# A change to a kernel

A Trainium2 kernel in Tile for eight cores. Each change is traced through the code before it is run; then its result is given, and at the end why.

## The inputs

From the reference program:

~~~python
D_MODEL = 1024
BATCH = 1
SEQ = 512
DEPTH = 1
ML_HEADS = 4
ML_HEAD_DIM = 128
ML_WIDTH = ML_HEADS * ML_HEAD_DIM
ML_CHUNK = 128
CONV_WIDTH = 4
ATT_Q_HEADS = 8
ATT_KV_HEADS = 2
ATT_HEAD_DIM = 64
ATT_WIDTH = ATT_Q_HEADS * ATT_HEAD_DIM
ATT_KV_WIDTH = ATT_KV_HEADS * ATT_HEAD_DIM
WINDOW = 128
ROPE_THETA = 10000.0
D_MIX = ML_WIDTH + ATT_WIDTH
COL_SIZES = (2 * ML_WIDTH, ML_WIDTH, ML_WIDTH, ML_HEADS, ML_HEADS, ATT_WIDTH, ATT_KV_WIDTH, ATT_KV_WIDTH)
SPLIT_POINTS = tuple(sum(COL_SIZES[:i + 1]) for i in range(len(COL_SIZES) - 1))
D_IN_PROJ = sum(COL_SIZES)
N_GROUPS = 4
EXPERTS_PER_GROUP = 8
N_EXPERTS = N_GROUPS * EXPERTS_PER_GROUP
TOP_K_INNER = 2
D_EXPERT = 256
LN_EPS = 1e-5
ALPHA = (2.0 * DEPTH) ** 0.25
BETA = (8.0 * DEPTH) ** -0.25
kernel_name = "hymba_mlstm_swa_hiermoe_deepnorm"
~~~

The reference program's inputs, by name, type and shape, before any split over the cores:

~~~text
x: bfloat16 [1, 512, 1024]
w_in: bfloat16 [1, 1024, 2824]
conv_w: bfloat16 [1, 4, 1024]
conv_b: bfloat16 [1, 1024]
mlstm_gate_bias: bfloat16 [1, 2, 4]
mlstm_norm_w: bfloat16 [1, 512]
attn_sinks: bfloat16 [1, 8]
w_out: bfloat16 [1, 1024, 1024]
ln1_w: bfloat16 [1, 1024]
ln1_b: bfloat16 [1, 1024]
w_group_router: bfloat16 [1, 1024, 4]
b_group_router: bfloat16 [1, 4]
w_expert_router: bfloat16 [1, 1024, 32]
b_expert_router: bfloat16 [1, 32]
w_exp_gate: bfloat16 [1, 32, 1024, 256]
w_exp_up: bfloat16 [1, 32, 1024, 256]
w_exp_down: bfloat16 [1, 32, 256, 1024]
ln2_w: bfloat16 [1, 1024]
ln2_b: bfloat16 [1, 1024]
~~~

## The kernel

This version passes the check below. Parts that the changes do not touch are left out, as marked.

~~~python
import math
import ml_dtypes
import numpy as np
import concourse.bass as bass
from concourse import mybir
from concourse.libnrt import PhysicalAddress
from concourse.replica_groups import get_dma_mask_from_physical, logical_to_physical_core_id
AL = mybir.AluOpType
AF = mybir.ActivationFunctionType
BF = mybir.dt.bfloat16
F32 = mybir.dt.float32
ALPHA = 2.0 ** 0.25
EPS = 1e-5
CAP = 64
EXT = 32
GROUPS = [list(range(8))]
def input_shard_spec():
    e = ("core_a", "core_b", "hbm")
    return {
        "w_exp_gate": (None, e, None, None),
        "w_exp_up": (None, e, None, None),
        "w_exp_down": (None, e, None, None),
    }
def _constants():
    ident = np.eye(128, dtype=np.float32)
    rot = np.zeros((128, 128), np.float32)
    for m in range(128):
        if m % 64 < 32:
            rot[m + 32, m] = -1.0
        else:
            rot[m - 32, m] = 1.0
    k, m = np.meshgrid(np.arange(128), np.arange(128), indexing="ij")
    strict = (k < m).astype(np.float32)
    fold = np.zeros((128, 4, 64), np.float32)
    for s in range(4):
        for p in range(16):
            fold[p::16, s, 16 * s + p] = 1.0
    cb = np.concatenate([ident, rot, strict, np.ones((128, 128), np.float32), fold.reshape(128, 256), np.repeat(np.eye(128, 4, dtype=np.float32), 64, 1)], 1)
    pair = 0.5 * (k % 64 == m % 64)
    iota = np.tile(np.arange(CAP, dtype=np.float32)[None] + 1, (128, 1))
    tie = np.tile(0.125 * (np.arange(32, dtype=np.float32) % 4)[None], (128, 1))
    quad = 0.25 * (k % 32 == m % 32)
    cf = np.concatenate([ident, (k <= m).astype(np.float32), pair, iota, iota + CAP, tie, quad], 1).astype(np.float32)
    hd = np.arange(128) % 32
    inv = (10000.0 ** (-np.arange(32, dtype=np.float32) / np.float32(32))).astype(np.float32)[hd]
# ... lines 46 to 52 left out
    for c in range(8):
        ok = band & (64 * c - 128 + j >= 0)
        am[c] = np.tile(np.where(ok, 0.0, -1e9), (2, 1))
# ... lines 56 to 65 left out
def kernel(tc, ins, outs):
# ... lines 67 to 73 left out
    ):
        n_names = [0]
        def T(shape, dt=BF, name=None, tag=None):
            n_names[0] += 1
            tag = tag or name or f"t{n_names[0]}"
            return sb.tile(shape, dt, name=f"{tag}_{n_names[0]}", tag=tag)
        def PS(shape=(128, 512), dt=F32, name=None):
            n_names[0] += 1
            return pp.tile(list(shape), dt, name=name or f"p{n_names[0]}", tag="bank")
        V, S, G, P = nc.vector, nc.scalar, nc.gpsimd, nc.tensor
# ... lines 84 to 88 left out
        D = nc.sync
        D.dma_start(out=x_sb[:, 0], in_=ins["x"][0, 0:128, :])
        S.dma_start(out=cb[:, 0:128], in_=cb_d[:, 0:128])
# ... lines 92 to 95 left out
        jj = pid % 2
        ident, rotm, strict, ones_b = (cb[:, 128 * q : 128 * q + 128] for q in range(4))
        fold = cb[:, 512:768].rearrange("p (s m) -> p s m", s=4)
        identf, utri, pairm = (cf[:, 128 * q : 128 * q + 128] for q in range(3))
        tie, quadm = cf[:, 512:544], cf[:, 544:672]
        W = ins["w_in"][0].rearrange("(k p) n -> p k n", p=128)
        wgt = T([128, 8, 8], BF, "wgt")
        wA = T([128, 8, 768], BF, "wA")
        wv = T([128, 8, 130], BF, "wv")
        wk = T([128, 8, 128], BF, "wk")
# ... lines 106 to 119 left out
        D.dma_start(out=wq[:], in_=W[:, :, bass.ds(hh * 128, 128)])
        D.dma_start(out=wA[:, :, 0:512], in_=W[:, :, 2056:2568])
        D.dma_start(out=wA[:, :, 512:768], in_=W[:, :, 2568:2824])
        D.dma_start(out=cf[:, 0:256], in_=cf_d[:, 0:256])
        D.dma_start(out=cb[:, 128:256], in_=cb_d[:, 128:256])
# ... lines 125 to 132 left out
        WO = ins["w_out"][0]
# ... lines 134 to 145 left out
        V.memset(lnrow[:], 0.0)
        for q, nm in enumerate(("ln1_w", "ln1_b", "ln2_w", "ln2_b")):
            G.dma_start(out=lnrow[q : q + 1, :], in_=ins[nm][:, :])
        wg = T([128, 4, 8, 256], BF, "wg")
# ... lines 150 to 152 left out
        for e in range(4):
            for k in (slice(0, 4), slice(4, 8)) if e == 1 else (slice(0, 8),):
                eld.append(D.dma_start(out=wg[:, e, k], in_=ins["w_exp_gate"][0, e].rearrange("(k p) n -> p k n", p=128)[:, k]))
            eld.append(D.dma_start(out=wu[:, e], in_=ins["w_exp_up"][0, e].rearrange("(k p) n -> p k n", p=128)))
# ... lines 157 to 186 left out
        def warm(n, cols=512):
            if n == 0:
                return
            pf = PS()
            for _ in range(n):
                P.matmul(pf[:, 0:cols], lhsT=fill[:, 0:128], rhs=fill[:, 0:cols], start=True, stop=True, skip_group_check=True)
        def fills(bank, n):
            for _ in range(n):
                P.matmul(bank[:, 384:512], lhsT=fill[:, 0:128], rhs=fill[:, 0:128], start=True, stop=True, skip_group_check=True)
        warm(5)
        for c in range(4):
            pt = PS((128, 8, 128), BF)
            for k in range(8):
                P.transpose(pt[:, k, :], x_sb[:, c, 128 * k : 128 * k + 128], ident)
            dst = xT[:, :, 128 + 128 * c : 256 + 128 * c]
            V.tensor_copy(dst[:, 0:5], pt[:, 0:5])
            S.copy(dst[:, 5:8], pt[:, 5:8])
        iob = T([128, 2, CAP], BF, "iob")
        V.tensor_copy(iob[:], cf[:, 384:512].rearrange("p (a c) -> p a c", a=2))
        xw = T([128, 8, 192], BF, "xw")
        xq = T([128, 8, 4, 68], BF, "xq")
        V.tensor_copy(
            xq[:], xT[:, :, bass.ds(jj * 64 + 124, 512)].rearrange("p k (i t) -> p k i t", t=128)[:, :, :, 0:68]
        )
        V.tensor_copy(xw[:], xT[:, :, bass.ds(pid * 64, 192)])
        warm(2)
        V.tensor_copy(wv[:, :, 128], wgt[:, :, bass.ds(hh, 1)].squeeze(2))
# ... lines 214 to 217 left out
        for c2 in range(2):
            pv = PS((128, 2, 130))
            for q in range(2):
                c = 2 * c2 + q
                for k in range(8):
                    P.matmul(
# ... lines 224 to 226 left out
                        start=(k == 0),
                        stop=False,
                        skip_group_check=True,
                    )
                P.matmul(pv[:, q, 128:130], lhsT=ones_r[:, 0:128], rhs=gb[:], start=False, stop=True, skip_group_check=True)
            V.tensor_copy(gates[:, 2 * c2 : 2 * c2 + 2, :], pv[:, :, 128:130])
            S.copy(vaug[:, 2 * c2 : 2 * c2 + 2, 0:128], pv[:, :, 0:128])
        gi, gf = gates[:, :, 0], gates[:, :, 1]
        ga = T([128, 4], F32, "ga")
# ... lines 236 to 244 left out
        pr = PS((128, 16), BF)
        P.transpose(pr[:, 0:10], rows[:, :], ident[0:10, 0:10])
        ccol = T([128, 10], F32, "ccol")
        V.tensor_copy(ccol[:], pr[:, 0:10])
        nwh = T([128, 1], F32, "nwh")
        V.tensor_scalar_mul(nwh[:], ccol[:, 8:9], 0.5 / ALPHA)
        diag = T([128, 4, 128], BF, "diag")
        for q in range(4):
            G.tensor_scalar_mul(diag[:, q], ident, ccol[:, q : q + 1])
        wr = T([128, 8, 36], BF, "wr")
        brow = T([1, 36], BF, "brow")
        G.dma_start(out=wr[:, :, 0:4], in_=ins["w_group_router"][0].rearrange("(k p) n -> p k n", p=128))
        G.dma_start(out=wr[:, :, 4:36], in_=ins["w_expert_router"][0].rearrange("(k p) n -> p k n", p=128))
        G.dma_start(out=brow[:, 0:4], in_=ins["b_group_router"][:, :])
        G.dma_start(out=brow[:, 4:36], in_=ins["b_expert_router"][:, :])
        pk = PS()
        for k in range(8):
            P.matmul(pk[:], lhsT=wk[:, k, :], rhs=xT[:, k, 128:640], start=(k == 0), stop=(k == 7))
        V.tensor_copy(ukp[:, 4:516], pk[:])
        pq = PS((128, 4, 68))
        for k in range(8):
            P.matmul(pq[:], lhsT=wq[:, k, :], rhs=xq[:, k], start=(k == 0), stop=(k == 7))
        uq = T([128, 4, 68], BF, "uq")
        V.tensor_copy(uq[:], pq[:])
        kc = T([128, 512], F32, "kc", tag="esb")
        S.activation(kc[:], ukp[:, 1:513], AF.Identity, bias=ccol[:, 9:10], scale=ccol[:, 4:5])
        for t in range(1, 4):
            V.scalar_tensor_tensor(kc[:], ukp[:, 1 + t : 513 + t], ccol[:, 4 + t : 5 + t], kc[:], AL.mult, AL.add)
        kT = T([128, 512], BF, "kT")
        tk = T([128, 512], F32, "tk")
        tk_op = S.activation(tk[:], kc[:], AF.Tanh, scale=0.5)
        S.activation(tk[:], tk[:], AF.Identity, bias=1.0)
        G.tensor_tensor(kT[:], tk[:], kc[:], AL.mult)
        pqk = PS((128, 448))
        for p in range(4):
            for k in range(8):
                for u in range(2):
                    o = 256 * u + 64 * p
                    P.matmul(
                        pqk[64 * u : 64 * u + 64, 64 * p : 64 * p + 64],
                        lhsT=wA[:, k, o : o + 64],
                        rhs=xw[:, k, 128:192],
                        start=(k == 0),
                        stop=(k == 7),
                        skip_group_check=True,
                        tile_position=(0, 64 * u),
                    )
        for k in range(8):
            P.matmul(pqk[:, 256:448], lhsT=wA[:, k, 512:640], rhs=xw[:, k, :], start=(k == 0), stop=(k == 7), skip_group_check=True)
        pb = PS((128, 4))
        P.matmul(pb[:], lhsT=utri, rhs=lf[:], start=True, stop=False, skip_group_check=True)
        P.matmul(pb[:, 1:4], lhsT=onesf[:], rhs=lfs[:, 0:3], start=False, stop=True, skip_group_check=True)
        bsb = T([128, 4], F32, "bsb")
        g4 = T([128, 4], F32, "g4")
        gbias = T([128, 4], F32, "gbias")
        V.tensor_tensor(g4[:], gi, pb[:], AL.subtract)
        V.tensor_scalar_mul(bsb[:], pb[:], -1.0)
        LC = math.log(0.25 * 128.0 ** -0.5)
        V.tensor_scalar_add(gbias[:], g4[:], LC)
        qk = T([128, 448], BF, "qk")
        qk_op = S.copy(qk[:], pqk[:])
        order = mybir.DependencyInfo(mybir.DependencyClass.NoSync, mybir.DependencyReason.SCHED_ONLY)
        tc.add_manual_dep(tk_op.ins, qk_op.ins.name, order, reason="the rotation waits for the other")
        warm(2)
        prot = PS((128, 448))
        P.matmul(prot[:], lhsT=rotm, rhs=qk[:], start=True, stop=True)
        pgr = PS((1, 512))
        for c in range(4):
            P.transpose(pgr[:, 128 * c : 128 * c + 128], g4[:, c : c + 1], identf)
        selj = T([128, 64], F32, "selj")
        V.tensor_copy(selj[:], identf[:, bass.ds(jj * 64, 64)])
        mrow = T([1, 512], F32, "mrow")
        mrow_op = V.tensor_tensor_scan(mrow[:], pgr[:], zrow[:], 0.0, AL.max, AL.max)
        nmq = T([1, 4, 64], BF, "nmq")
        mrow4 = mrow[:].rearrange("o (i t) -> o i t", t=128)
        nmq_op = V.tensor_scalar_mul(nmq[:], mrow4[:, :, bass.ds(jj * 64, 64)], -1.0)
        r1 = T([128, 448], BF, "r1")
        r2 = T([128, 448], BF, "r2")
        qkr = T([128, 448], BF, "qkr")
        def rope_mul(out, src, tab):
            t3 = cs[:, tab, 128:192].unsqueeze(1).to_broadcast([128, 4, 64])
            V.tensor_tensor(out[:, 0:256].rearrange("p (q t) -> p q t", t=64), src[:, 0:256].rearrange("p (q t) -> p q t", t=64), t3, AL.mult)
            V.tensor_tensor(out[:, 256:448], src[:, 256:448], cs[:, tab, :], AL.mult)
        rope_mul(r1, qk, 0)
        rope_mul(r2, prot, 1)
        qkr_op = V.tensor_tensor(qkr[:], r1[:], r2[:], AL.add)
        tc.add_manual_dep(mrow_op.ins, qkr_op.ins.name, order, reason="the attention scores wait for the other")
        pqc = PS((128, 4, 64))
        for t in range(4):
            P.matmul(pqc[:], lhsT=diag[:, t], rhs=uq[:, :, 1 + t : 65 + t], start=(t == 0), stop=False)
        P.matmul(pqc[:], lhsT=cbias[:], rhs=ones_r[:, 0:256], start=False, stop=True)
        qT = T([128, 4, 64], BF, "qT")
        tq = T([128, 4, 64], F32, "tq")
        S.activation(tq[:], pqc[:], AF.Tanh, scale=0.5)
        qT_op = V.scalar_tensor_tensor(qT[:], tq[:], 1.0, pqc[:], AL.add, AL.mult)
        pab = [PS(), PS()]
        pa = [b[:, 0:384].rearrange("p (a t) -> p a t", a=2) for b in pab]
        for b in pa:
            P.matmul(b, lhsT=ident, rhs=amask.unsqueeze(1).to_broadcast([128, 2, 192]), start=True, stop=False, skip_group_check=True)
        segs = [(0, 0, 256), (0, 256, 192), (1, 0, 128), (1, 128, 64)]
        pE = [PS(), PS()]
        for b in pE:
            P.matmul(b[:, 0:448], lhsT=fill[:, 0:128], rhs=fill[:, 0:448], start=True, stop=False, skip_group_check=True)
        for c, (bk, o, n) in enumerate(segs):
            P.matmul(pE[bk][:, o : o + 64], lhsT=ident, rhs=cmask, start=False, stop=False, skip_group_check=True)
        for p in range(4):
            for u in range(2):
                r = slice(64 * u, 64 * u + 64)
                P.matmul(pa[p // 2][r, p % 2], lhsT=qkr[r, 64 * p : 64 * p + 64], rhs=qkr[r, 256:448], start=False, stop=True, skip_group_check=True, tile_position=(64 * u, 64 * u))
        esb = T([128, 2, 448], F32, "esb")
        for c, (bk, o, n) in enumerate(segs):
            P.matmul(pE[bk][:, o : o + n], lhsT=ones_r[:, 0:128], rhs=nmq[:, c:4, :], start=False, stop=True, skip_group_check=True)
        pav = PS((128, 2, 128))
        for k in range(8):
            P.matmul(pav[:, 0], lhsT=xw[:, k, 0:128], rhs=wA[:, k, 640:768], start=(k == 0), stop=(k == 7), skip_group_check=True)
        for k in range(8):
            P.matmul(pav[0:64, 1], lhsT=xw[:, k, 128:192], rhs=wA[:, k, 640:768], start=(k == 0), stop=(k == 7), skip_group_check=True)
        av = T([128, 2, 128], BF, "av")
        S.copy(av[:, 0], pav[:, 0])
        S.copy(av[0:64, 1], pav[0:64, 1])
        for c, (bk, o, n) in enumerate(segs):
            S.activation(esb[:, bk, o : o + n], pE[bk][:, o : o + n], AF.Exp, bias=gbias[:, c : c + 1])
        sink8 = T([128, 4], F32, "sink8")
        V.tensor_scalar_mul(sink8[:], sink[:], 8.0)
        mx = T([128, 4], F32, "mx")
        for b in range(2):
            mx_op = V.reduce_max(mx[:, 2 * b : 2 * b + 2], pa[b], mybir.AxisListType.X)
            if b == 0:
                tc.add_manual_dep(mx_op.ins, nmq_op.ins.name, order, reason="the decay weights wait for the other")
        V.tensor_max(mx[:], mx[:], sink8[:])
        tc.add_manual_dep(qT_op.ins, mx_op.ins.name, order, reason="the exponentials wait for the other")
        nmx = T([128, 4], F32, "nmx")
        V.tensor_scalar_mul(nmx[:], mx[:], -0.125)
        esk = T([128, 4], F32, "esk")
        esk_op = V.tensor_tensor(esk[:], nmx[:], sink[:], AL.add)
        pS = [PS(), PS()]
        wsb = T([128, 2, 448], BF, "wsb")
        for c, (bk, o, n) in enumerate(segs):
            P.matmul(pS[bk][:, o : o + n], lhsT=kT[:, 128 * c : 128 * c + 128], rhs=qT[:, c:4, :], start=True, stop=True, skip_group_check=True)
        w0_op = V.tensor_tensor(wsb[:, 0, 0:448], esb[:, 0, 0:448], pS[0][:, 0:448], AL.mult)
        tc.add_manual_dep(w0_op.ins, esk_op.ins.name, order, reason="the exponentials are waited for")
        wsb_op = V.tensor_tensor(wsb[:, 1, 0:192], esb[:, 1, 0:192], pS[1][:, 0:192], AL.mult)
        pog = PS((128, 4, 64))
        for k in range(8):
            P.matmul(pog[:], lhsT=wo[:, k, :], rhs=xq[:, k, :, 4:68], start=(k == 0), stop=(k == 7))
        og = T([128, 4, 64], F32, "og")
        S.activation(og[:], pog[:], AF.Tanh, scale=0.5)
        og_op = V.tensor_scalar(og[:], og[:], 1.0, nwh[:], AL.add, AL.mult)
        tc.add_manual_dep(og_op.ins, wsb_op.ins.name, order, reason="the weights are waited for")
        S.activation(esk[:], esk[:], AF.Exp)
        V.tensor_scalar_mul(esk[:], esk[:], ALPHA)
        pr_sb = T([128, 4, 192], BF, "pr_sb")
        ssum = T([128, 4], F32, "ssum")
        pm = pE[1][:, 448:450]
        for u in range(2):
            P.matmul(
                pm[64 * u : 64 * u + 64, :],
                lhsT=selj[:],
                rhs=bsb[:].rearrange("p (i u) -> p u i", u=2)[:, u],
                start=True,
                stop=False,
                skip_group_check=True,
                tile_position=(0, 64 * u),
            )
        for ip in range(2):
            P.matmul(pm[:, ip : ip + 1], lhsT=nmq[:, 2 * ip : 2 * ip + 2, :], rhs=ones_r[:, 0:1], start=False, stop=True, skip_group_check=True)
        em = T([128, 2], F32, "em")
        em_op = S.activation(em[:], pm, AF.Exp)
        for p in range(4):
            e_op = S.activation(pr_sb[:, p], pa[p // 2][:, p % 2], AF.Exp, bias=nmx[:, p : p + 1], scale=0.125, accum_out=ssum[:, p : p + 1])
            if p == 2:
                tc.add_manual_dep(e_op.ins, em_op.ins.name, order, reason="the denominators are waited for")
        pn = PS((128, 2, 129))
        for i in range(4):
            r = slice(64 * (i % 2), 64 * (i % 2) + 64)
            for c in range(i + 1):
                bk, o, n = segs[c]
                P.matmul(
                    pn[r, i // 2],
                    lhsT=wsb[:, bk, o + 64 * (i - c) : o + 64 * (i - c) + 64],
                    rhs=vaug[:, c, :],
                    start=(c == 0),
                    stop=(c == i),
                    skip_group_check=True,
                    tile_position=(0, 64 * (i % 2)),
                )
        rcv = T([128, 8, 64], BF, "rcv")
        with tc.collective(replica_groups=GROUPS, shared_outs=[rcv[:]], sems=1) as cc:
            plc = PS((128, 8, 4), BF)
            for k in range(8):
                P.transpose(plc[:, k], lnrow[0:4, 128 * k : 128 * k + 128], ident[0:4, 0:4])
            lnc = T([128, 8, 4], F32, "lnc")
            S.copy(lnc[:], plc[:])
            st6 = T([128, 2, 6], F32, "st6")
            mv = T([128, 2, 2], F32, "mv")
            dd = T([128, 2], F32, "dd")
            V.scalar_tensor_tensor(dd[:], pn[:, :, 128], -1.0, em[:], AL.mult, AL.max)
            V.bn_stats(st6[:, 0], pn[:, 0, 0:128])
            V.tensor_tensor(dd[:], dd[:], pn[:, :, 128], AL.max)
            V.bn_stats(st6[:, 1], pn[:, 1, 0:128])
            V.scalar_tensor_tensor(dd[:], dd[:], EPS, dd[:], AL.mult, AL.mult)
            for ip in range(2):
                V.bn_aggr(mv[:, ip], st6[:, ip])
            V.tensor_tensor(dd[:], dd[:], mv[:, :, 1], AL.add)
            rr = T([128, 2], F32, "rr")
            G.tensor_tensor(rr[:], dd[:], mhalf[:], AL.pow)
            wrs = T([128, 2, 8, 36], F32, "wrs", tag="esb")
            for u in range(2):
                G.tensor_tensor(wrs[:, u], wr[:], lnc[:, :, u : u + 1].to_broadcast([128, 8, 36]), AL.mult)
            V.scalar_tensor_tensor(ssum[:], ssum[:], ALPHA, esk[:], AL.mult, AL.add)
            rs = T([128, 4], F32, "rs")
            V.reciprocal(rs[:], ssum[:])
            prn = T([128, 4, 192], BF, "prn")
            for p in range(4):
                p_op = V.tensor_scalar_mul(prn[:, p], pr_sb[:, p], rs[:, p : p + 1])
            hb = T([128, 2, 128], BF, "hb")
            for ip in range(2):
                h_op = V.tensor_scalar(hb[:, ip], pn[:, ip, 0:128], mv[:, ip, 0:1], rr[:, ip : ip + 1], AL.subtract, AL.mult)
                tc.add_manual_dep(h_op.ins, p_op.ins.name, order, reason="the probabilities fill the wait for the norm")
            lnp = T([128, 2, 512], BF, "lnp")
            lnq = T([128, 2, 256], BF, "lnq")
            for q in range(4):
                pl_ = PS()
                w_ = 64 if q < 2 else 32
                for n in range(128 // w_):
                    P.matmul(
                        pl_[w_ * n : w_ * n + w_, 0 : 8 * w_],
                        lhsT=cb[:, 768 + 64 * q : 768 + 64 * q + w_],
                        rhs=lnrow[:, 8 * w_ * n : 8 * w_ * n + 8 * w_],
                        start=True,
                        stop=True,
                        skip_group_check=True,
                        tile_position=(0, w_ * n),
                    )
                S.copy(lnp[:, q] if q < 2 else lnq[:, q - 2], pl_[:, 0 : 8 * w_])
            pt1 = PS((128, 4, 128), BF)
            pt2 = PS((64, 4, 128), BF)
            pht = PS((128, 4, 64), BF)
            warm(2)
            for p in range(4):
                P.transpose(pt1[:, p], prn[:, p, 0:128], ident)
                P.transpose(pt2[:, p], prn[:, p, 128:192], ident)
            for ip in range(2):
                P.transpose(pht[:, 2 * ip : 2 * ip + 2, :], hb[:, ip], ident)
            snd4 = snd[:].rearrange("p (i j) t -> p i j t", j=2)
            snd_op = V.tensor_tensor(snd4[:, :, bass.ds(jj, 1), :].squeeze(2), pht[:], og[:], AL.mult)
            (sem,) = cc.sems
            inc = cc.remote_dma_broadcast_einops(rcv[:], snd[:], remote_sem=sem, rearrange="R p S f -> S p R f")
            cc.wait_inc(sem, inc, acquire=[rcv[:]])
        xg = T([128, 4, 1024], BF, "xg")
        cg, mg = T([128, 4, 32], BF, "cg"), T([128, 4, 32], BF, "mg")
        with tc.collective(replica_groups=GROUPS, shared_outs=[xg[:], cg[:], mg[:]], sems=5) as cc:
            ptA = T([128, 4, 128], BF, "ptA")
            ptB = T([64, 4, 128], BF, "ptB")
            V.tensor_copy(ptA[:], pt1[:])
            S.copy(ptB[:], pt2[:])
            py = PS()
            P.matmul(py[:], lhsT=ident, rhs=xo[:], start=True, stop=False, skip_group_check=True)
            po = PS((128, 4, 64))
            rs2 = [slice(64 * u, 64 * u + 64) for u in range(2)]
            for u, r in enumerate(rs2):
                P.matmul(po[r], lhsT=av[:, 0, r], rhs=ptA[:, :, r], start=True, stop=False, skip_group_check=True, tile_position=(0, 64 * u))
            for u, r in enumerate(rs2):
                P.matmul(po[r], lhsT=av[0:64, 1, r], rhs=ptB[:, :, r], start=False, stop=True, skip_group_check=True, tile_position=(0, 64 * u))
            aT = T([128, 4, 64], BF, "aT")
            aT_op = V.tensor_copy(aT[:], po[:])
            def oproj(k, f, first, last):
                for n in range(2):
                    P.matmul(
                        py[64 * n : 64 * n + 64, :],
                        lhsT=f,
                        rhs=wout[:, k, 512 * n : 512 * n + 512],
                        start=first,
                        stop=last,
                        skip_group_check=True,
                        tile_position=(0, 64 * n),
                    )
            for q in range(4):
                oproj(4 + q, aT[:, q], False, False)
            mT = T([128, 4, 64], BF, "mT")
            rc4 = rcv[:].rearrange("p (h j) t -> p h j t", j=2)
            mT_op = V.tensor_tensor(mT[:], rc4[:, :, 0, :], rc4[:, :, 1, :], AL.add)
            for q in range(4):
                oproj(q, mT[:, q], False, q == 3)
            def norm_stats(psum, m4):
                s6 = T([128, 6], F32, "s6")
                first = V.bn_stats(s6[:], psum)
                V.bn_aggr(m4[:, 0:2], s6[:])
                last = V.scalar_tensor_tensor(m4[:, 4:6], m4[:, 0:4:2], m4[:, 0:1], m4[:, 1:4:2], AL.mult, AL.add)
                return m4, first, last
            def norm_scale(psum, m4, mean, w, tag):
                mu = PS((128, 6))
                P.matmul(mu[:], lhsT=onesf[0:1, :], rhs=epsr[:], start=True, stop=False)
                P.matmul(mu[:], lhsT=mean, rhs=m4, start=False, stop=True)
                v = T([128, 1], F32, "v")
                V.tensor_scalar(v[:], mu[:, 0:1], mu[:, 5:6], mu[:, 4:5], AL.mult, AL.add)
                rs_ = T([128, 1], F32, "rs_")
                G.tensor_tensor(rs_[:], v[:], mhalf[:, 0:1], AL.pow)
                a = T([128, w.shape[-1]], F32, "a", tag=tag)
                V.scalar_tensor_tensor(a[:], psum, mu[:, 0:1], w, AL.subtract, AL.mult)
                return mu, rs_, a
            def norm_apply(scaled, b, out):
                return V.scalar_tensor_tensor(out, scaled[2][:], scaled[1][:], b, AL.mult, AL.add)
            wrh = T([128, 2, 8, 36], BF, "wrh", tag="wsb")
            w_op = V.tensor_copy(wrh[:, 0], wrs[:, 0])
            tc.add_manual_dep(w_op.ins, aT_op.ins.name, order, reason="the out projection waits for the other")
            w_op = V.tensor_tensor(wrh[:, 1], wrs[:, 0], wrh[:, 0], AL.subtract)
            tc.add_manual_dep(w_op.ins, mT_op.ins.name, order, reason="the out projection waits for the other")
            wsum = T([128, 2, 36], F32, "wsum")
            s_op = V.reduce_sum(wsum[:], wrs[:].rearrange("p u k n -> p u n k"), mybir.AxisListType.X)
            tc.add_manual_dep(s_op.ins, mT_op.ins.name, order, reason="the out projection waits for the other")
            m4 = norm_stats(py[:], m4s[:, 0])[0]
            zb = T([128, 512], BF, "zb", tag="r1")
            S.copy(zb[:], py[:])
            pc = PS((64, 2, 36))
            P.matmul(pc[:], lhsT=onesf[:, 0:64], rhs=wsum[:], start=True, stop=False, skip_group_check=True)
            P.matmul(pc[:, 1], lhsT=ones_r[:, 0:64], rhs=brow[:], start=False, stop=True, skip_group_check=True)
            warm(3)
            cwb = T([64, 2, 36], F32, "cwb")
            S.copy(cwb[:], pc[:])
            x1 = T([128, 512], BF, "x1")
            sc = norm_scale(py[:], m4, pairm, lnp[:, 0], "tk")
            px = PS((128, 4, 128), BF)
            for t in range(4):
                P.transpose(px[:, t], zb[:, 128 * t : 128 * t + 128], ident)
            zT = T([128, 4, 128], BF, "zT", tag="r2")
            S.copy(zT[:], px[:])
            pl = PS((64, 36))
            L = T([64, 36], F32, "L")
            for n in range(2):
                for t in range(4):
                    for u in range(2):
                        P.matmul(
                            pl[:],
                            lhsT=zT[:, t, 64 * n : 64 * n + 64],
                            rhs=wrh[:, u, 4 * n + t, :],
                            start=(n == 0 and t == 0 and u == 0),
                            stop=(n == 1 and t == 3 and u == 1),
                        )
            t36 = T([64, 36], F32, "t36")
            V.scalar_tensor_tensor(t36[:], cwb[:, 0], sc[0][0:64, 5:6], pl[:], AL.mult, AL.add)
            norm_apply(sc, lnp[:, 1], x1[:])
            V.scalar_tensor_tensor(L[:], t36[:], sc[1][0:64], cwb[:, 1], AL.mult, AL.add)
            warm(6)
            parts = ((0, 0, 512), (1, 0, 256), (1, 256, 512))
            xinc = []
            def send_x(n, lo, hi):
                xinc.append(
                    cc.remote_dma_broadcast_einops(
                        xg[:, :, 512 * n + lo : 512 * n + hi],
                        x1[64 * n : 64 * n + 64, lo:hi],
                        remote_sem=cc.sems[len(xinc)],
                        repeat="R (s p) f -> S (R p) s f",
                        sizes={"s": 4},
                    )
                )
            send_x(*parts[0])
            gm = T([64, 1], F32, "gm")
            V.reduce_max(gm[:], L[:, 0:4], mybir.AxisListType.X)
            pen = T([64, 4], F32, "pen")
            V.tensor_scalar(pen[:], L[:, 0:4], gm[:], -1e30, AL.is_lt, AL.mult)
            ngm = T([64, 1], F32, "ngm")
            V.tensor_scalar_mul(ngm[:], gm[:], -1.0)
            eg = T([64, 4], F32, "eg")
            gs = T([64, 1], F32, "gs")
            S.activation(eg[:], L[:, 0:4], AF.Exp, bias=ngm[:], accum_out=gs[:])
            Em = T([64, 32], F32, "Em")
            V.tensor_tensor(
                Em[:].rearrange("p (g e) -> p g e", e=8),
                L[:, 4:36].rearrange("p (g e) -> p g e", e=8),
                pen[:].unsqueeze(2).to_broadcast([64, 4, 8]),
                AL.add,
            )
            top = T([64, 8], F32, "top")
            V.max(top[:], Em[:])
            ownm = T([64, 32], BF, "ownm")
            V.tensor_single_scalar(ownm[:], Em[:], top[:, 1:2], AL.is_ge)
            minc = cc.remote_dma_broadcast_einops(mg[:], ownm[:], remote_sem=cc.sems[4], repeat="R (s p) f -> S (R p) s f", sizes={"s": 4})
            send_x(*parts[1])
            send_x(*parts[2])
            cc.wait_inc(cc.sems[4], minc, acquire=[mg[:]])
# ... lines 626 to 638 left out
            tc.add_manual_dep(c_op.ins, msk_op.ins.name, order, reason="the slots are waited for")
            cinc = cc.remote_dma_broadcast_einops(cg[:], comb[:], remote_sem=cc.sems[3], repeat="R (s p) f -> S (R p) s f", sizes={"s": 4})
            cc.wait_inc(cc.sems[3], cinc, acquire=[cg[:]])
            for t, (n, lo, hi) in enumerate(parts):
                cc.wait_inc(cc.sems[t], xinc[t], acquire=[xg[:, :, 512 * n + lo : 512 * n + hi]])
        sync = mybir.DependencyInfo(mybir.DependencyClass.Sync, mybir.DependencyReason.DATA)
        for q, (a_, b_) in enumerate(zip(eld, eld[3:])):
            tc.add_manual_dep(b_.ins, a_.ins.name, sync, reason="three loads in flight")
        tc.add_manual_dep(eld[2].ins, snd_op.ins.name, sync, reason="behind the mixer exchange")
        tc.add_manual_dep(eld[7].ins, msk_op.ins.name, sync, reason="behind the router's exchange")
        def gather_banks():
            pg = [PS((128, 2, 256)) for _ in range(4)]
            for b in pg:
                P.matmul(b[:], lhsT=fill[:, 0:128], rhs=fill[:], start=True, stop=False, skip_group_check=True)
            return pg
        banks = gather_banks()
        prk = PS((128, 4, 4))
        P.matmul(prk[:], lhsT=strict, rhs=msk[:], start=True, stop=False, skip_group_check=True)
        for s in range(3):
            P.matmul(
                prk[:, s + 1 : 4],
                lhsT=ones_b,
                rhs=msk[:, s : s + 1, :].to_broadcast([128, 3 - s, 4]),
                start=False,
                stop=(s == 2),
                skip_group_check=True,
# ... lines 665 to 672 left out
        def gather(sel, xe, pg):
            for s, d in [(s, d) for s in range(4) for d in range(6)] + [(s, d) for s in range(4) for d in (6, 7)]:
                P.matmul(pg[d // 2][:, d % 2], lhsT=xg[:, s, 128 * d : 128 * d + 128], rhs=sel[:, s], start=False, stop=(s == 3 and d % 2 == 1), skip_group_check=True)
            for d2 in range(4):
                if d2 % 2 == 0:
                    op = V.tensor_copy(xe[:, 2 * d2 : 2 * d2 + 2], pg[d2][:])
                else:
                    S.copy(xe[:, 2 * d2 : 2 * d2 + 2], pg[d2][:])
            return op
        def slot_select():
            sel = T([128, 4, 4, CAP], BF, "sel", tag="mrow")
            for s in range(4):
                V.tensor_tensor(
                    sel[:, s],
                    iob[:, 0:1].to_broadcast([128, 4, CAP]),
                    valb[:, s].unsqueeze(2).to_broadcast([128, 4, CAP]),
                    AL.is_equal,
                )
            return sel
        def slot_transpose(sel):
            selT = T([128, 2, 512], BF, "selT", tag="zrow")
            for st in range(2):
                pst = PS((128, 512), BF)
                for s in range(4):
                    P.transpose(pst[:, 128 * s : 128 * s + 128], sel[:, s, 2 * st : 2 * st + 2, :], ident)
                if st == 0:
                    V.tensor_copy(selT[:, st], pst[:])
                else:
                    S.copy(selT[:, st], pst[:])
            pw = PS((128, 2, 2))
            for st in range(2):
# ... lines 704 to 709 left out
        def gate_up(blocks, tag, w=CAP):
            nb = len(blocks)
            hT = T([128, nb, 2, w], BF, "hT" + tag)
            pgu = PS((128, 2, nb, 2, w))
            for u, (bg, bu, bx) in enumerate(blocks):
                for gu, w_ in ((0, bg), (1, bu)):
                    for ft in range(2):
# ... lines 717 to 730 left out
        def expert_pair(xe, st):
            es_ = (2 * st, 2 * st + 1)
            return gate_up([(wg[:, e], wu[:, e], xe[:, :, 64 * e : 64 * e + 64]) for e in es_], str(st))
        def down_pair(hT, wsl, osb, st):
            for n in range(2):
                pd = PS()
                for ft in range(2):
                    for u in range(2):
                        P.matmul(
# ... lines 740 to 744 left out
                            skip_group_check=True,
                            tile_position=(0, 64 * u),
                        )
                if n == 0:
                    V.tensor_scalar_mul(osb[:, st, 0:512], pd[:], wsl[:, st : st + 1])
                else:
                    S.activation(osb[:, st, 512:1024], pd[:], AF.Copy, scale=wsl[:, st : st + 1])
        def scatter(selT, osb, n, s):
            pyy = PS()
            for st in range(2):
                P.matmul(
                    pyy[:],
                    lhsT=selT[:, st, 128 * s : 128 * s + 128],
                    rhs=osb[:, st, 512 * n : 512 * n + 512],
                    start=(st == 0),
                    stop=(st == 1),
                    skip_group_check=True,
                )
            return pyy
# ... lines 764 to 768 left out
        tc.add_manual_dep(wc_op.ins, xe_op.ins.name, order, reason="the slots are waited for")
# ... lines 770 to 775 left out
        oha = T([128, 8, 4], F32, "oha")
        V.tensor_tensor(oha[:], cnt2[:].rearrange("p (c e) -> p c e", e=4), cmx[:].unsqueeze(2).to_broadcast([128, 8, 4]), AL.is_ge)
        oh = T([128, 4], F32, "oh")
        V.tensor_copy(oh[:], oha[:, bass.ds(pid, 1), :].squeeze(1))
# ... lines 780 to 788 left out
        def extra_load(t_, nm):
            D.dma_start(out=t_[:], in_=ins[nm][0, bass.ds(ev, 1)].rearrange("e (k p) n -> p (e k) n", p=128))
        for e in range(2, 4):
            D.dma_start(out=wd[:, e], in_=ins["w_exp_down"][0, e].rearrange("(k p) n -> p k n", p=128))
        extra_load(wd5, "w_exp_down")
        ohb = oh[:].unsqueeze(1).to_broadcast([128, 4, 4])
        vo = T([128, 4, 4], F32, "vo")
        val5 = T([128, 4], BF, "val5")
# ... lines 797 to 800 left out
        for u in range(4):
            s5_op = V.tensor_tensor(
                sel5[:, :, u],
                iob[:, 1:2, 0:EXT].to_broadcast([128, 4, EXT]),
                val5[:].unsqueeze(2).to_broadcast([128, 4, EXT]),
                AL.is_equal,
            )
            if u > 0:
                tc.add_manual_dep(s5_op.ins, xe_op.ins.name, order, reason="the slots are waited for")
# ... lines 810 to 826 left out
        for d in range(8):
            for s in range(4):
                P.matmul(pg5[:, d], lhsT=xg[:, s, 128 * d : 128 * d + 128], rhs=sel5[:, s, 0], start=(s == 0), stop=(s == 3), skip_group_check=True)
        S.copy(xe5[:], pg5[:])
        evc = nc.values_load(eidx[0:1, 0:1], engines=[mybir.EngineType.DVE], min_val=0, max_val=3)
        for w5, w_ in ((wg5, wg), (wu5, wu)):
            w5_op = V.tensor_copy(w5[:], w_[:, bass.ds(evc, 1)].squeeze(1))
            tc.add_manual_dep(w5_op.ins, xe_op.ins.name, order, reason="the slots are waited for")
# ... lines 835 to 848 left out
        for s in range(4):
            P.transpose(pst5[:, 128 * s : 128 * s + 128], sel5[:, s], ident)
        S.copy(selT5[:], pst5[:])
        pd5 = PS()
        for ft in range(2):
            for q in range(4):
                P.matmul(
# ... lines 856 to 860 left out
                    skip_group_check=True,
                    tile_position=(0, 32 * q),
                )
        osb5 = T([128, 512], BF, "osb5")
        V.tensor_scalar_mul(osb5[:], pd5[:], wsl5[:])
        nr = nc.values_load(nblk[0:1, 0:1], min_val=0, max_val=8)
        ys = T([128, 4, 1024], BF, "ys", tag="x_sb")
        yr = T([128, 4, 1024], BF, "yr", tag="wA")
        for s2 in range(2):
            pyy = [PS() for _ in range(4)]
            def scatter_extra():
                for q in range(4):
                    r = slice(32 * q, 32 * q + 32)
                    P.matmul(
                        pyy[q][:],
                        lhsT=selT5[r, 256 * s2 + 128 * (q // 2) : 256 * s2 + 128 * (q // 2) + 128],
                        rhs=osb5[r, :],
                        start=(s2 == 1),
                        stop=(s2 == 0),
                        skip_group_check=True,
                        tile_position=(32 * q, 0),
                    )
            if s2 == 1:
# ... lines 884 to 897 left out
            for s in range(2):
                V.tensor_copy(ys[:, 2 * s2 + s, 0:512], pyy[2 * s][:])
                S.copy(ys[:, 2 * s2 + s, 512:1024], pyy[2 * s + 1][:])
        def fold_half(h, partials):
            z = PS((128, 256))
            for q in range(4):
                P.matmul(
                    z[32 * q : 32 * q + 32, :],
                    lhsT=ident[:, 64 * (q // 2) + 32 * h : 64 * (q // 2) + 32 * h + 32],
                    rhs=x1[:, 256 * (q % 2) : 256 * (q % 2) + 256],
                    start=True,
                    stop=False,
                    skip_group_check=True,
                    tile_position=(0, 32 * q),
                )
            for part in partials:
                for s in (2 * h, 2 * h + 1):
                    for q in range(4):
                        P.matmul(
                            z[32 * q : 32 * q + 32, :],
                            lhsT=fold[:, s, 32 * h : 32 * h + 32],
                            rhs=part[:, s, 256 * q : 256 * q + 256],
                            start=False,
                            stop=(s % 2 == 1 and part is partials[-1]),
                            skip_group_check=True,
                            tile_position=(0, 32 * q),
                        )
            return z
        def to_rank0(cc, sem, buf):
            inc = 0
            for arm in tc.SwitchCoreId([mybir.EngineType.Pool], n=128):
# ... lines 929 to 932 left out
                if r == 0:
                    cc.wait_inc(sem, sum(bin(m).count("1") for m in masks[1:]), acquire=[buf])
                else:
                    to = PhysicalAddress.from_phys(phys[0])
                    cc.remote_dma(
                        buf[:, r], buf[:, 0], remote_sem=sem, pid=to.pnc, routing_id=to.rid, dma_engine_mask=masks[r]
                    )
        def store(h, buf):
            o = outs[0][0].rearrange("(r h p) (q f) -> h q p r f", r=8, h=2, q=4)[h]
            for q in range(4):
                (D if q % 2 == 0 else S).dma_start(out=o[q], in_=buf[32 * q : 32 * q + 32])
        with tc.collective(replica_groups=GROUPS, shared_outs=[yr[:], fa[:]], sems=6) as cc:
            incs = []
# ... lines 946 to 948 left out
                        yr[:, t : t + 1], ys[:, t : t + 1], remote_sem=cc.sems[t], rearrange="R (S p) s f -> S (R p) s f", sizes={"S": 8}
                    )
                )
            def arrived(h):
                for t in (2 * h, 2 * h + 1):
                    cc.wait_inc(cc.sems[t], incs[t], acquire=[yr[:, t : t + 1]])
# ... lines 955 to 962 left out
            tc.add_manual_dep(fin0.ins, m1_op.ins.name, order, reason="the last half's chain is the longer one")
# ... lines 964 to 989 left out
                inc = cc.remote_dma_broadcast_einops(yrx, ysx, remote_sem=sem, rearrange="R (S p) s f -> S (R p) s f", sizes={"S": 8})
# ... lines 991 to 1001 left out
~~~

## The check

Each version is built for the chip and then run in the instruction-level simulator with its race detector on. The run must end, and the outputs must be finite and agree with the reference within bounds. A version can fail by a data race, a semaphore race, a deadlock, NaN or inf, wrong values, a read of memory that it has not written, or a refusal by the build. The simulator fills memory that was never written with NaN and refuses most reads of bytes that still belong to an earlier tile. Tile gives a tile its slot at its first write; tiles of one tag take their slots in the order in which the code first writes them, while other ready work may be reordered; a deadlock over slots is found when the kernel is built.

## Change 1, to the kernel above

~~~diff
--- before.py
+++ after.py
@@ -358,10 +358,10 @@
         for k in range(8):
             P.matmul(pav[:, 0], lhsT=xw[:, k, 0:128], rhs=wA[:, k, 640:768], start=(k == 0), stop=(k == 7), skip_group_check=True)
         for k in range(8):
-            P.matmul(pav[0:64, 1], lhsT=xw[:, k, 128:192], rhs=wA[:, k, 640:768], start=(k == 0), stop=(k == 7), skip_group_check=True)
+            P.matmul(pav[:, 1], lhsT=xw[:, k, 128:192].unsqueeze(1).to_broadcast([128, 2, 64]), rhs=wA[:, k, 640:768], start=(k == 0), stop=(k == 7), skip_group_check=True)
         av = T([128, 2, 128], BF, "av")
         S.copy(av[:, 0], pav[:, 0])
-        S.copy(av[0:64, 1], pav[0:64, 1])
+        S.copy(av[:, 1], pav[:, 1])
         for c, (bk, o, n) in enumerate(segs):
             S.activation(esb[:, bk, o : o + n], pE[bk][:, o : o + n], AF.Exp, bias=gbias[:, c : c + 1])
         sink8 = T([128, 4], F32, "sink8")
@@ -478,12 +478,13 @@
                     )
                 S.copy(lnp[:, q] if q < 2 else lnq[:, q - 2], pl_[:, 0 : 8 * w_])
             pt1 = PS((128, 4, 128), BF)
-            pt2 = PS((64, 4, 128), BF)
+            pt2 = PS((128, 2, 128), BF)
             pht = PS((128, 4, 64), BF)
             warm(2)
             for p in range(4):
                 P.transpose(pt1[:, p], prn[:, p, 0:128], ident)
-                P.transpose(pt2[:, p], prn[:, p, 128:192], ident)
+                if p % 2:
+                    P.transpose(pt2[:, p // 2], prn[:, p - 1 : p + 1, 128:192], ident)
             for ip in range(2):
                 P.transpose(pht[:, 2 * ip : 2 * ip + 2, :], hb[:, ip], ident)
             snd4 = snd[:].rearrange("p (i j) t -> p i j t", j=2)
@@ -495,19 +496,22 @@
         cg, mg = T([128, 4, 32], BF, "cg"), T([128, 4, 32], BF, "mg")
         with tc.collective(replica_groups=GROUPS, shared_outs=[xg[:], cg[:], mg[:]], sems=5) as cc:
             ptA = T([128, 4, 128], BF, "ptA")
-            ptB = T([64, 4, 128], BF, "ptB")
+            ptB = T([128, 2, 128], BF, "ptB")
             V.tensor_copy(ptA[:], pt1[:])
             S.copy(ptB[:], pt2[:])
             py = PS()
             P.matmul(py[:], lhsT=ident, rhs=xo[:], start=True, stop=False, skip_group_check=True)
-            po = PS((128, 4, 64))
+            po = [PS((128, 2, 64)) for _ in range(2)]
             rs2 = [slice(64 * u, 64 * u + 64) for u in range(2)]
+            for w in range(2):
+                for u, r in enumerate(rs2):
+                    P.matmul(po[w][r], lhsT=av[:, 0, r], rhs=ptA[:, w:4:2, r], start=True, stop=False, skip_group_check=True, tile_position=(0, 64 * u))
             for u, r in enumerate(rs2):
-                P.matmul(po[r], lhsT=av[:, 0, r], rhs=ptA[:, :, r], start=True, stop=False, skip_group_check=True, tile_position=(0, 64 * u))
-            for u, r in enumerate(rs2):
-                P.matmul(po[r], lhsT=av[0:64, 1, r], rhs=ptB[:, :, r], start=False, stop=True, skip_group_check=True, tile_position=(0, 64 * u))
+                for w, k in enumerate(rs2):
+                    P.matmul(po[w][r], lhsT=av[k, 1, r], rhs=ptB[k, :, r], start=False, stop=True, skip_group_check=True, tile_position=(64 * w, 64 * u))
             aT = T([128, 4, 64], BF, "aT")
-            aT_op = V.tensor_copy(aT[:], po[:])
+            aT_op = V.tensor_copy(aT[:, 0:4:2], po[0][:])
+            S.copy(aT[:, 1:4:2], po[1][:])
             def oproj(k, f, first, last):
                 for n in range(2):
                     P.matmul(
~~~

### Trace

**Step 1. The hunks, in order.**
- Hunk 1a: `pav[:, 1]` is now written on 128 partitions. The stationary operand is `xw[:, k, 128:192]` repeated twice with step 0. The bank is still `pav`.
- Hunk 1b: `S.copy(av[:, 1], pav[:, 1])` copies all 128 partitions.
- Hunk 2: `pt2` becomes (128, 2, 128) BF, one PSUM bank. Two paired transposes replace four.
- Hunk 3a: `ptB` becomes [128, 2, 128] under its own tag.
- Hunk 3b: `po` becomes two banks under tag "bank". The probability matmuls are split by `w`, and the second contraction runs at row tiles 0 and 64.
- Hunk 3c: `aT` is filled by Vector (heads 0 and 2) and Scalar (heads 1 and 3).
- No semaphore line or wait is altered.

**Step 2. The duplicated values.** `xw[:, k, 128:192]` is [128, 64]. `unsqueeze(1)` gives [128, 1, 64], and the broadcast gives [128, 2, 64], so M = 128. `rhs=wA[:, k, 640:768]` has N = 128, and `pav[:, 1]` is [128, 128]. Output partition m holds key 128 + (m mod 64), so partitions 64–127 repeat 0–63.

Does `start=(k == 0)` spoil `pav[:, 0]`? The Trainium skill's PSUM page states that such a matmul clears the written-bits of the whole bank over the quadrants it writes, and leaves the data. The `pav[:, 0]` group has already had its k = 7 matmul in program order, so nothing accumulates there again. At k = 0 columns 128–255 are overwritten, and k = 1 to 7 add. Its bytes are kept.

**Step 3. Is the repeated stationary operand legal?** Dim 0 still steps one partition, and the later dims are [0, 2] and [1, 64] along it, both inside the row. `lhsT=nmq[:, 2 * ip : 2 * ip + 2, :]` shows a three-dim stationary operand, but that one merges into one run, while this does not. The Trainium skill does not say that a repeated column is refused. A builder refusal cannot be excluded from the printed lines, so a small doubt stays.

**Step 4. The copy into `av`.** All of `pav[:, 1]` is written by the k loop, and `S.copy(av[:, 1], ...)` writes partitions 0–127. Formerly `av[64:128, 1]` was unwritten. The new reader `av[k, 1, r]` with k = 64:128 therefore finds written bytes.

**Step 5. The paired transposes.** The `if p % 2` fires at p = 1 and p = 3.
- p = 1: input `prn[:, 0:2, 128:192]`, [128, 2, 64], output `pt2[:, 0]`, [128, 128].
- p = 3: input `prn[:, 2:4, 128:192]`, output `pt2[:, 1]`.

Column 64·a + j of the input is head 2i + a, key 128 + j, so partition 64·w + j of `pt2[:, i]` holds head 2i + w. Are both heads ready? `prn` 0 to 3 are written by the `p_op` loop above, in code order before the transposes.

Output rows are 128 elements of 2 bytes, unit step, starting at bytes 0 and 256. This is the even, aligned case that the PSUM page gives as landing each element at its own address. The input with a gap between heads is the second non-merging stationary pattern; its dim 0 is a plain partition step, and the later dims stay inside the row of 768 elements. A transpose of a 3-D input into a 2-D output already stands in `sel[:, s, 2 * st : 2 * st + 2, :]`, so the shape form is accepted.

**Step 6. `ptB`.** `pt2` is (128, 2, 128) and `ptB` is the same. All 128 partitions and both blocks are written. Bytes per partition fall from 1024 to 512, so space does not grow.

**Step 7. The split of the heads.** For w = 0, `ptA[:, 0:4:2, r]` is heads 0 and 2; for w = 1, heads 1 and 3. Each is [128, 2, 64], N = 128, into `po[w][r]`, [64, 2, 64].

The second contraction, by hand:
- u = 0, w = 0: `av[0:64, 1, 0:64]`, `ptB[0:64, :, 0:64]`, position (0, 0), into `po[0][0:64]`. Rows 0–63 of `ptB` are heads 0 and 2.
- u = 0, w = 1: `av[64:128, 1, 0:64]`, `ptB[64:128, :, 0:64]`, position (64, 0), into `po[1][0:64]`, heads 1 and 3.
- u = 1, w = 1: position (64, 64), into `po[1][64:128]`, columns 64–127.

Each position matches the operand's start partition (0 or 64) and the output's. The heads agree with step 5, and the value columns `r` follow kv head u as before.

**Step 8. Do row tiles collide in a bank?** The PSUM page warns that different row tiles of one mode writing one bank × quadrant raise a collision. Row tile 0 writes only `po[0]` and row tile 64 only `po[1]`, and these are two live tiles in different banks. Each bank first takes the K = 128 matmuls, which occupy all rows, including those of the later half tile. The skill's measured collision concerns tiles of one mode, not this mix; the passing code has the mix in `pa`, where a full-row `ident` matmul is followed by tiles (0, 0) and (64, 64).

**Step 9. Written-bits in `po`.** `start=True` with u = 0 clears quadrants 0 and 1, with u = 1 quadrants 2 and 3. Each bank has both starts before any `start=False`, and each later matmul covers the same columns 0–127. Every element is written once and added to once.

**Step 10. Does the extra bank deadlock?** The order of first writes is `pf`, `pt1`, `pt2`, `pht`, `py`, `po[0]`, `po[1]`, `pc`. The pool's declaration is left out. `pt1` and `pt2` are freed by the copies to `ptA` and `ptB`, `pht` by `snd_op`, and both `po` banks by copies that need no later bank. Only `py` lives on. That is at most a few banks of the eight, and apart from `py`'s no release depends on a later tile; `pn` too is released by the `hb` operations before them.

**Step 11. `aT`.** Vector writes `aT[:, 0:4:2]` from `po[0]`: indices 0 and 2, matching heads 0 and 2. Scalar writes indices 1 and 3 from `po[1]`. The engines read different banks, so no bank is shared. `oproj(4 + q, aT[:, q], ...)` reads all four; Tile derives the waits on both writers from the accesses. The order `w_op` after `aT_op` is between two Vector instructions and needs nothing from Scalar's copy, so it adds no cycle. The new name `w` and the loop variable `k` are bound in the kernel's scope; `oproj`, `gate_up` and `norm_scale` use their own.

**Step 12. Weighing.** No race, stale read, wrong index or slot cycle was found. The riskiest new access is `av[64:128, 1, r]` against `ptB[64:128]`; it is closed by `S.copy(av[:, 1], pav[:, 1])` and the paired transpose. What remains is a refusal of the non-merging stationary patterns, which nothing printed supports. The forecast is that the version passes.

Verdict before the run: it passes the check (chance of passing: 85 in 100).

### Result

The version was refused by the build.

~~~text
AssertionError: matmul: the stationary operand (lhsT) lowers to [[1536, 128], [0, 2], [1, 64]], which must be a [K, M] pattern with exactly one free dimension (got 3 dims including the partition dim); slice or rearrange lhsT so its free dims merge (the compiler back end: "RHS AP can only have one free dimension")
~~~

## Trying a fix

The message names a stationary operand `[[1536, 128], [0, 2], [1, 64]]`. `xw` is `[128, 8, 192]`, so its row is 8 × 192 = 1536 elements; hunk 1a's `xw[:, k, 128:192].unsqueeze(1).to_broadcast([128, 2, 64])` adds the step of 0. A merge would need an outer step of 64, so two free dimensions remain where one is allowed. Hunk 2 repeats the slip: a transpose computes `in.T @ identity`, so `prn[:, p - 1 : p + 1, 128:192]` is stationary, with steps 192 and 1 over 2 × 64. The repair must fill both halves of `pav[:, 1]` from plain slices, which two column tiles do as in `pqk`. It must also pack the heads' tails at step 64 before the paired transposes, which one copy into a `[128, 4, 64]` tile does.

~~~diff
--- before.py
+++ after.py
@@ -359,5 +359,6 @@
             P.matmul(pav[:, 0], lhsT=xw[:, k, 0:128], rhs=wA[:, k, 640:768], start=(k == 0), stop=(k == 7), skip_group_check=True)
         for k in range(8):
-            P.matmul(pav[:, 1], lhsT=xw[:, k, 128:192].unsqueeze(1).to_broadcast([128, 2, 64]), rhs=wA[:, k, 640:768], start=(k == 0), stop=(k == 7), skip_group_check=True)
+            for u in range(2):
+                P.matmul(pav[64 * u : 64 * u + 64, 1], lhsT=xw[:, k, 128:192], rhs=wA[:, k, 640:768], start=(k == 0), stop=(k == 7), skip_group_check=True, tile_position=(0, 64 * u))
         av = T([128, 2, 128], BF, "av")
         S.copy(av[:, 0], pav[:, 0])
@@ -458,4 +459,6 @@
             for p in range(4):
                 p_op = V.tensor_scalar_mul(prn[:, p], pr_sb[:, p], rs[:, p : p + 1])
+            prw = T([128, 4, 64], BF, "prw")
+            S.copy(prw[:], prn[:, :, 128:192])
             hb = T([128, 2, 128], BF, "hb")
             for ip in range(2):
@@ -485,5 +488,5 @@
                 P.transpose(pt1[:, p], prn[:, p, 0:128], ident)
                 if p % 2:
-                    P.transpose(pt2[:, p // 2], prn[:, p - 1 : p + 1, 128:192], ident)
+                    P.transpose(pt2[:, p // 2], prw[:, p - 1 : p + 1, :], ident)
             for ip in range(2):
                 P.transpose(pht[:, 2 * ip : 2 * ip + 2, :], hb[:, ip], ident)
~~~

Both stationary operands now have one free dimension: 64 contiguous columns of `xw`, and 2 × 64 = 128 merged columns of `prw`. Each column tile clears only its own quadrants' written-bits, after the `pav[:, 0]` group has ended. `prw` adds 512 bytes per partition, exactly what `ptB` gave up. The copy reads finished `prn` values and forms no cycle. The main risk is a fault behind the refusal, in the row tiles of `po`. Chance of passing: 88 in 100.

The patched version passed the check.

The run confirms that the three hunks together pass the check; the patched version was not run on a chip. They cure the fault: the duplicated keys and the paired transposes stay, and both operands merge. No run tested the `prw` hunk alone. The patch gives up the single 128-column matmul per `k` and adds a Scalar copy. The tails could instead be placed side by side in `prn` itself, where the `p_op` loop writes them.

## Why change 1 failed

The rule that decides the case comes from the message: outside `perf_mode=DoubleRow`, the free dims of a matmul's stationary operand must merge into exactly one. Before the change the lines kept it without any care: `xw[:, k, 128:192]` and `prn[:, p, 128:192]` were each a single run of 64 elements. That the rule also refuses the paired `prn` slice remains likely, since the build stopped at the first operand.

On a chip. The build refuses this version, so no program exists and nothing reaches a chip.

The trace in hindsight. Step 3 reached the failing operand and even noted that it does not merge while `nmq[:, 2 * ip : 2 * ip + 2, :]` does. It then reduced this to "a small doubt"; step 12 said "nothing printed supports" a refusal.

Step 5 named a second non-merging pattern and set it aside with "so the shape form is accepted", citing `sel[:, s, 2 * st : 2 * st + 2, :]`. That precedent does not carry over: `sel` is [128, 4, 4, 64], so two neighbouring blocks of 64 merge into one run of 128, which the `prn` slice does not.

The print offered a hint, though not the rule. Step-0 broadcasts in the passing matmuls stand on the moving side, such as `rhs=amask.unsqueeze(1).to_broadcast([128, 2, 192])`, and the multi-dim stationary operands with printed shapes merge. That contrast deserved more weight than a remainder. The head pairing of step 5, the tile positions of step 7 and the written-bits of step 9 hold in the patched version too.

To carry over. When a change slices or broadcasts a matmul's `lhsT` (outside `perf_mode=DoubleRow`) or, likely under the same rule, a PE transpose's data, lower it by hand to step and count pairs and check that its free dims merge into one; a multi-dim operand that merges, or one on the moving side, is no precedent for one that does not merge.
